# A change to a kernel

A Trainium2 kernel in raw Bass. Each change is traced through the code before it is run; then its result is given, and at the end why.

## The inputs

From the reference program:

~~~python
D_MODEL = 1024
BATCH = 1
SEQ = 256
DEPTH = 2
CHUNK = 64
N_MIXERS = 2
N_SSM_LAYERS = (DEPTH + N_MIXERS - 1) // N_MIXERS
N_ATTN_LAYERS = DEPTH // N_MIXERS
SSM_GROUP = 16
SSM_GROUPS = D_MODEL // SSM_GROUP
SSM_STATE = 64
DT_MIN = 1e-3
DT_MAX = 1e-1
DIFF_HEAD_DIM = 64
DIFF_HEADS = D_MODEL // (2 * DIFF_HEAD_DIM)
V_HEAD_DIM = 2 * DIFF_HEAD_DIM
ROPE_THETA = 10000.0
Q_BLOCK = 128
N_EXPERT_GROUPS = 4
EXPERTS_PER_GROUP = 8
TOP_K = 2
D_EXPERT = D_MODEL // 4
EPS = 1e-6
kernel_name = "hybrid_s5_diffattn_hiermoe_stream"
_drawn_inputs = setup_inputs
def setup_inputs(seed: int = 0) -> dict:
    key = jax.random.key(seed)
    ks = jax.random.split(key, 32)
    f32 = jnp.float32
    def nrm(k, shape, scale):
        return jax.random.normal(k, shape, f32) * scale
    NA, NB, L = N_SSM_LAYERS, N_ATTN_LAYERS, DEPTH
    G, P, HG = SSM_GROUPS, SSM_STATE, SSM_GROUP
    NG, NE, F = N_EXPERT_GROUPS, EXPERTS_PER_GROUP, D_EXPERT
    D = D_MODEL
    n_idx = jnp.arange(P, dtype=f32)
    return {
        'x': nrm(ks[0], (BATCH, SEQ, D), 1.0),
        'norm_mix_g': 1.0 + nrm(ks[1], (L, D), 0.02),
        'norm_ffn_g': 1.0 + nrm(ks[2], (L, D), 0.02),
        'final_norm_g': 1.0 + nrm(ks[3], (D,), 0.02),
        'ssm_w_in': nrm(ks[4], (NA, D, D), D ** -0.5),
        'ssm_lam_re': -0.5 + nrm(ks[5], (NA, G, P), 0.01),
        'ssm_lam_im': math.pi * n_idx + nrm(ks[6], (NA, G, P), 0.01),
        'ssm_log_dt': jax.random.uniform(ks[7], (NA, G), f32, math.log(DT_MIN), math.log(DT_MAX)),
        'ssm_b_re': nrm(ks[8], (NA, G, P, HG), (0.5 / HG) ** 0.5),
        'ssm_b_im': nrm(ks[9], (NA, G, P, HG), (0.5 / HG) ** 0.5),
        'ssm_c_re': nrm(ks[10], (NA, G, HG, P), (0.5 / P) ** 0.5),
        'ssm_c_im': nrm(ks[11], (NA, G, HG, P), (0.5 / P) ** 0.5),
        'ssm_d': nrm(ks[12], (NA, D), 1.0),
        'ssm_w_glu': nrm(ks[13], (NA, D, 2 * D), D ** -0.5),
        'attn_w_qkv': nrm(ks[14], (NB, D, 3 * D), D ** -0.5),
        'attn_lambda_q1': nrm(ks[15], (NB, DIFF_HEAD_DIM), 0.1),
        'attn_lambda_k1': nrm(ks[16], (NB, DIFF_HEAD_DIM), 0.1),
        'attn_lambda_q2': nrm(ks[17], (NB, DIFF_HEAD_DIM), 0.1),
        'attn_lambda_k2': nrm(ks[18], (NB, DIFF_HEAD_DIM), 0.1),
        'attn_subln_g': 1.0 + nrm(ks[19], (NB, V_HEAD_DIM), 0.02),
        'attn_w_o': nrm(ks[20], (NB, D, D), D ** -0.5),
        'moe_w_router_group': nrm(ks[21], (L, D, NG), D ** -0.5),
        'moe_b_router_group': nrm(ks[22], (L, NG), 0.01),
        'moe_w_router_expert': nrm(ks[23], (L, D, NG, NE), D ** -0.5),
        'moe_b_router_expert': nrm(ks[24], (L, NG, NE), 0.01),
        'moe_w_gate': nrm(ks[25], (L, NG, NE, D, F), D ** -0.5),
        'moe_w_up': nrm(ks[26], (L, NG, NE, D, F), D ** -0.5),
        'moe_w_down': nrm(ks[27], (L, NG, NE, F, D), F ** -0.5),
    }
def setup_inputs(seed=0):
    import zlib
    import numpy as np
    out = dict(_drawn_inputs(seed))
    spreads = {}
    factors = {'final_norm_g': 3.013, 'ssm_lam_re': 8.0, 'attn_subln_g': 3.108}
    for name, (base, spread) in spreads.items():
        noise = np.random.default_rng([zlib.crc32(name.encode()), seed]).standard_normal(out[name].shape)
        drawn = base * np.exp(spread * noise) if base else spread * noise
        out[name] = __import__('jax').numpy.asarray(drawn.astype(out[name].dtype))
    for name, factor in factors.items():
        out[name] = (out[name] * factor).astype(out[name].dtype)
    return out
~~~

## The kernel

This version passes the check below. Parts that the changes do not touch are left out, as marked.

~~~python
import math
from contextlib import ExitStack
import numpy as np
import concourse.bass as bass
from concourse import mybir
F32 = mybir.dt.float32
I32 = mybir.dt.int32
BF16 = mybir.dt.bfloat16
ALU = mybir.AluOpType
ACT = mybir.ActivationFunctionType
AX = mybir.AxisListType
P = 128
D = 1024
T = 256
TT = T // P
KD = D // P
EPS = 1e-6
SB = 4
M = T // SB
PAIRS = 32
PC = 32
OCT = 8
# ... lines 23 to 25 left out
NG, NE, FE = 4, 8, 256
E = NG * NE
# ... lines 28 to 31 left out
UNIT = 4096
UNITS = 6
NO = -1.0e30
C_ID = 0
# ... lines 36 to 44 left out
def constants():
# ... lines 46 to 54 left out
    cos, sin = np.cos(ang).astype(np.float32), np.sin(ang).astype(np.float32)
# ... lines 56 to 62 left out
def spread(ap, axis, n):
    a = ap.unsqueeze(axis)
    shape = list(a.shape)
    shape[axis] = n
    return a.to_broadcast(shape)
def build(nc, a, out):
    with ExitStack() as ctx:
# ... lines 70 to 72 left out
        def sem(name):
            return ctx.enter_context(nc.semaphore(name))
        ring = sb("ring", [P, UNITS, UNIT])
        x = sb("x", [P, TT, D])
        xr = sb("xr", [P, TT, KD, P])
        hT = sb("hT", [P, KD, T])
        gains = sb("gains", [P, 2, D])
        con = sb("con", [P, C_N])
        wr = sb("wr", [P, 2, KD, NG + E])
        rb = sb("rb", [P, 2, NG + E])
        small = sb("small", [P, 64])
        cum = [sb(f"cum{l}", [P, 17], I32) for l in range(2)]
        work = sb("work", [P, 18560])
        ps = ctx.enter_context(nc.psum_tensor("ps", [P, 8, 512], F32))
        ident = con[:, C_ID:C_ID + P]
        before = con[:, C_BEFORE:C_BEFORE + P]
        ones = con[:, C_ONES:C_ONES + P]
        def part(off, n):
# ... lines 91 to 116 stand in the diff
        W1T = pre[:, 2048:4096].rearrange("p (i r c) -> p i r c", i=2, r=OCT)
        Bn = pre[:, 4096:5120].rearrange("p (i r c) -> p i r c", i=2, r=PAIRS)
        Bb = pre[:, 5120:6144].rearrange("p (i r c) -> p i r c", i=2, r=PAIRS)
        Cn = pre[:, 6144:7168].rearrange("p (i c s) -> p i c s", i=2, c=KD)
        Cc = pre[:, 7168:8192].rearrange("p (i r c) -> p i r c", i=2, r=PAIRS)
# ... lines 122 to 131 stand in the diff
        o += 1024
        sel = part(o, 128).bitcast(BF16).rearrange("p (a s) -> p a s", a=TT)
        o += 128
        scw = part(o, 256).rearrange("p (a s) -> p a s", a=TT)
        o += 256
        sil = part(o, 256)
# ... lines 138 to 184 left out
        s_con, s_x, s_lam, s_bc, s_router, s_gain0, s_gain, s_att, s_wo = (
            sem(n) for n in ("con_in", "x_in", "lam_in", "bc_in", "router_in", "gain0_in", "gain_in", "att_in", "wo_in"))
        landed = [sem(f"landed{u}") for u in range(UNITS)]
        used = [sem(f"used{u}") for u in range(UNITS)]
        out_done = sem("out_done")
        dstep, pstep = sem("dve_steps"), sem("pool_steps")
        squares, var_ready, root_ready, normed = (sem(n) for n in ("squares", "var_ready", "root_ready", "normed"))
        hT_psum, hT_ready = sem("hT_psum"), sem("hT_ready")
        mixed = sem("mixed")
# ... lines 194 to 205 stand in the diff
        logits_done, gate_sub, gate_exp, mask_ready, pos_done, cum_ready = (
            sem(n) for n in ("logits_done", "gate_sub", "gate_exp", "mask_ready", "pos_done", "cum_ready"))
        sel_built, sel_ready, sw_turned, sw_ready, gathered, xg_ready = (
            sem(n) for n in ("sel_built", "sel_ready", "sw_turned", "sw_ready", "gathered", "xg_ready"))
        hidT_kept, down_ready, back_ready = sem("hidT_kept"), sem("down_ready"), sem("back_ready")
        gu_done, sil_ready, hid_ready, hid_turned, down_done, y_ready, scattered, x_added = (
            sem(n) for n in ("gu_done", "sil_ready", "hid_ready", "hid_turned", "down_done",
                             "y_ready", "scattered", "x_added"))
        qkv_done, qkv_kept, v_kept, qk_turned, qkT_ready = (
            sem(n) for n in ("qkv_done", "qkv_kept", "v_kept", "qk_turned", "qkT_ready"))
        lam_sum, lam_exp = sem("lam_sum"), sem("lam_exp")
        scores_done, peak_ready, exp_ready, att_ready, att_turned, attT_ready, av_done = (
            sem(n) for n in ("scores_done", "peak_ready", "exp_ready", "att_ready", "att_turned", "attT_ready", "av_done"))
        osq, ovar, oroot, o_ready, o_turned, oT_ready, wo_done = (
            sem(n) for n in ("osq", "ovar", "oroot", "o_ready", "o_turned", "oT_ready", "wo_done"))
        final_ready = sem("final_ready")
        win = [ring[:, u, :].rearrange("p (k n) -> p k n", k=KD) for u in range(UNITS)]
        gu = [ring[:, u, :].rearrange("p (e g k f) -> p e g k f", e=QE, g=2, k=2) for u in range(4)]
        dn = [ring[:, 4 + u, :].rearrange("p (e n) -> p e n", e=QE) for u in range(2)]
        def qround(l, q):
            return l * (NQ + 1) + 1 + q
        MOST = 2 * MAXPASS * NQ
        def passes_of(eng, l, q):
            return (eng.value_load(cum[l][0:1, bass.ds(q + NQ, 1)], min_val=0, max_val=MOST),
# ... lines 230 to 258 stand in the diff
                    w = a[name][l].rearrange("g e r c -> (g e) (r c)")
                    return w[bass.ds(q * QE, QE), :]
                base = l + 1 + before_q
                for u in range(4):
                    sp.wait_ge(used[u], base)
                    for g, name in enumerate(("moe_w_gate", "moe_w_up")):
                        src = experts(name).rearrange("e (p n) -> p e n", p=P)[:, :, 512 * u:512 * u + 512]
                        sp.dma_start(gu[u][:, :, g, :, :].rearrange("p e k f -> p e (k f)"), src).then_inc(landed[u], 16)
                for u in range(2):
                    sp.wait_ge(used[4 + u], base)
                    src = experts("moe_w_down").rearrange("e (k p n) -> p k e n", k=2, p=P)
                    for half in range(2):
                        sp.dma_start(dn[u][:, 2 * half:2 * half + 2, :],
                                     src[:, u, 2 * half:2 * half + 2, :]).then_inc(landed[4 + u], 16)
            for l in range(2):
                before_q = 0 if l == 0 else total
                quartet(l, 0)
                if l == 0:
                    sp.wait_ge(g_ready, 64)
                    sp.wait_ge(mixed, 4)
                    sp.dma_start(wo, a["attn_w_o"][0].rearrange("(k p) n -> p k n", p=P)).then_inc(s_wo, 16)
                sp.wait_ge(cum_ready, l + 1)
# ... lines 281 to 284 left out
                if l == 0:
                    for u in range(UNITS):
                        sp.wait_ge(used[u], total + 1)
                        columns(u, a["attn_w_qkv"][0], 512 * u, True)
            for tt in range(TT):
                sp.wait_ge(final_ready, tt + 1)
                sp.dma_start(out[0, tt * P:(tt + 1) * P, :], xr[:, tt, :, :].rearrange("p k q -> p (k q)")).then_inc(out_done, 16)
            sp.wait_ge(out_done, 32)
        @block.gpsimd
        def _(pool):
            def gain(i, src):
                pool.dma_start(gains[:, i % 2, :], src.partition_broadcast(P)).then_inc(s_gain, 16)
            def pool_link(ins, n):
# ... lines 298 to 312 stand in the diff
                pw = lambda i: spread(Pw[:, i, 1:5, pr].rearrange("p j r -> p r j"), 3, 16)
                cc = lambda i: spread(Cc[:, i, pr, :], 2, SB)
                for i in range(2):
                    pool.tensor_tensor(v4(t3), pw(0 if i == 0 else 2), cc(0), ALU.mult).then_inc(pstep, 1)
                    pool_link(pool.tensor_tensor(v4(t4), pw(1 if i == 0 else 0), cc(1), ALU.mult), n + 2)
                    for g in range(2):
                        h = slice(64 * g, 64 * g + 64)
                        dst = W2[h, i, pr, :].rearrange("p r (s c) -> p r s c", s=SB)[:, :, :, 16 * g:16 * g + 16]
                        ins = pool.tensor_tensor(dst, v4(t3)[h], v4(t4)[h], ALU.subtract)
                        if g == 0:
                            ins.then_inc(pstep, 1)
# ... lines 324 to 329 stand in the diff
                    pool.tensor_tensor(xr[:], xr[:], parts[i], ALU.subtract).then_inc(rest_ready, 1)
            split(0)
            for i, g in ((2, a["norm_mix_g"][1]), (3, a["norm_ffn_g"][1]), (4, a["final_norm_g"])):
                pool.wait_ge(s_gain, 16 * (i - 1))
                pool.wait_ge(normed, 2 * (i - 1))
                if i == 4:
# ... lines 336 to 338 left out
            pool.wait_ge(s_gain, 64)
        @block.scalar
        def _(act):
            def dma(dst, src, s):
                act.dma_start(dst, src).then_inc(s, 16)
            dma(lam[:, 0, :], a["ssm_lam_re"][0].rearrange("(r g) p -> r (g p)", g=2), s_lam)
# ... lines 345 to 358 stand in the diff
                                   accum_out=small[:, 8 + tt:9 + tt]).then_inc(squares, 1)
                act.wait_ge(var_ready, i + 1)
                act.activation(small[:, 12:14], small[:, 10:12], ACT.Sqrt).then_inc(root_ready, 1)
                if i < 4:
                    act.wait_ge(hT_psum, i + 1)
                    for b in range(4):
                        act.copy(hT[:, 2 * b:2 * b + 2, :].rearrange("p k t -> p (k t)"), ps[:, b, :]).then_inc(hT_ready, 1)
            act.wait_ge(s_x, 16)
            norm(0)
            act.wait_ge(s_lam, 64)
            act.activation(small[0:32, 2:4], small[0:32, 0:2], ACT.Exp).then_inc(dt_ready, 1)
            act.wait_ge(er_ready, 1)
            act.activation(lam[:, 4, :], lam[:, 2, :], ACT.Exp).then_inc(sin_ready, 1)
            act.wait_ge(arg_ready, 1)
            act.activation(lam[:, 5, :], lam[:, 5, :], ACT.Sin).then_inc(sin_ready, 1)
            act.activation(lam[:, 6, :], lam[:, 6, :], ACT.Sin).then_inc(sin_ready, 1)
# ... lines 375 to 410 stand in the diff
                    quad, s = n // 4, n % 4
                    src = ps[32 * s:32 * s + 32, b, :].rearrange("p (c a m) -> p c a m", c=2, a=4)[:, :, quad, :]
                    dst = gT[32 * quad:32 * quad + 32, 2 * b:2 * b + 2, :].rearrange("p c (m s) -> p c m s", s=SB)[:, :, :, s]
                    act.activation(dst, src, ACT.Gelu_apprx_tanh).then_inc(g_ready, 1)
            for n in range(4):
# ... lines 416 to 419 left out
            def moe(l):
                act.wait_ge(logits_turned, l + 1)
                act.copy(lgT[0:NG + E, :], ps[0:NG + E, 4, 0:T]).then_inc(logits_kept, 1)
                act.copy(parts[0], xr[:]).then_inc(part_ready, 1)
# ... lines 424 to 427 left out
                for i in range(2):
                    act.wait_ge(rest_ready, 2 * l + i + 1)
                    act.copy(parts[i + 1], xr[:]).then_inc(part_ready, 1)
                act.wait_ge(cum_ready, l + 1)
                with act.Fori(0, NQ) as q:
                    n0, passes = passes_of(act, l, q)
                    with act.Fori(0, passes) as p:
                        n = n0 + p
                        act.wait_ge(sw_turned, n + 1)
                        act.copy(kept[:, bass.ds(p, 1), 256:512].rearrange("p n c -> p (n c)"), ps[:, 3, 0:256]).then_inc(sw_ready, 1)
                        act.wait_ge(gathered, 2 * n + 2)
                        act.copy(xg[:, 4:8, :].rearrange("p k s -> p (k s)"), ps[:, 1, :]).then_inc(xg_ready, 1)
                        act.wait_ge(gu_done, n + 1)
                        act.activation(sil, ps[:, 2, 0:256], ACT.Silu).then_inc(sil_ready, 1)
                    with act.Fori(0, passes) as p:
# ... lines 443 to 445 left out
                        act.copy(swT, kept[:, bass.ds(p, 1), 256:512].rearrange("p n c -> p (n c)")).then_inc(back_ready, 1)
                        act.wait_ge(down_done, n + 2)
                        act.copy(yy[:, 0:512], ps[:, 4, :]).then_inc(y_ready, 1)
                total = passes_through(act, l)
                act.wait_ge(x_added, 2 * total + 2)
# ... lines 451 to 467 left out
            def soft(g):
                b, _, heads, sbank, _, _, _ = groups[g]
                keys = P * (b + 1)
                row = soft_row[:, g % 2, :]
# ... lines 472 to 529 left out
        def _(dve):
            count = [0]
            def link(ins):
                count[0] += 1
                ins.then_inc(dstep, 1)
                dve.wait_ge(dstep, count[0])
            TTo, TS, STT, RED = dve.tensor_tensor, dve.tensor_scalar, dve.scalar_tensor_tensor, dve.tensor_reduce
            def norm(i):
                dve.wait_ge(squares, 2 * i + 2)
                TS(small[:, 10:12], small[:, 8:10], 1.0 / D, EPS, ALU.mult, ALU.add).then_inc(var_ready, 1)
# ... lines 540 to 544 left out
                    dve.wait_ge(s_gain, 16 * i)
                for tt in range(TT):
                    if i < 4:
                        STT(xr[:, tt, :, :], x[:, tt, :].rearrange("p (q k) -> p k q", k=KD), small[:, 14 + tt:15 + tt],
                            gains[:, i % 2, :].rearrange("p (q k) -> p k q", k=KD), ALU.mult, ALU.mult).then_inc(normed, 1)
# ... lines 550 to 556 stand in the diff
            V = lambda n: lam2[:, n, :]
            dve.wait_ge(dt_ready, 1)
            dtb = spread(small[0:32, 2:4], 2, 64)
            two = lambda v: v.rearrange("p (g c) -> p g c", g=2)
            TTo(two(L(2)), two(L(0)), dtb, ALU.mult).then_inc(er_ready, 1)
            link(TTo(two(L(3)), two(L(1)), dtb, ALU.mult))
# ... lines 563 to 575 left out
            dve.sem_inc(arg_ready, 1)
# ... lines 577 to 583 left out
            link(TS(V(3), V(1), -1.0, None, ALU.add))
            link(TTo(V(4), V(3), L(0), ALU.mult))
            link(TTo(V(5), V(2), L(1), ALU.mult))
            link(TTo(V(4), V(4), V(5), ALU.add))
            link(TTo(V(5), V(2), L(0), ALU.mult))
            link(TTo(V(6), V(3), L(1), ALU.mult))
# ... lines 590 to 622 stand in the diff
            for i in range(2):
                TTo(r16(t1), Bn[:, i, :, :], spread(sc2[:, 0, :], 2, 16), ALU.mult)
                link(TTo(r16(t2), Bn[:, 1 - i, :, :], spread(sc2[:, 1, :], 2, 16), ALU.mult))
# ... lines 626 to 641 stand in the diff
                if o >= 1:
                    dve.wait_ge(w1_turned, o)
                for i in range(2):
                    TTo(v3(t1), pw(0), bb(i), ALU.mult)
                    link(TTo(v3(t2), pw(1), bb(1 - i), ALU.mult))
                    for g in range(2):
                        h = slice(64 * g, 64 * g + 64)
                        ins = TTo(W1[h, i, :, 1:4, 16 * g:16 * g + 16], v3(t1)[h], v3(t2)[h], ALU.add if i else ALU.subtract)
                        if g == 0:
                            ins.then_inc(dstep, 1)
# ... lines 652 to 671 stand in the diff
                link(TTo(sig[:, 1, :], ps[:, 4 + 2 * (n % 2), :], sig[:, 0, :], ALU.mult))
                TTo(x[:, tt, 512 * c:512 * c + 512], x[:, tt, 512 * c:512 * c + 512], sig[:, 1, :], ALU.add).then_inc(mixed, 1)
            def first_best(dst, v, n, best, tmp, least):
                link(RED(best, v, AX.X, ALU.max))
                link(TTo(tmp, v, spread(best, 2, n), ALU.is_equal))
                link(STT(tmp, tmp, -16.0, spread(con[:, C_SLOT:C_SLOT + n], 1, TT), ALU.mult, ALU.add))
                link(RED(least, tmp, AX.X, ALU.min))
                link(TTo(dst, tmp, spread(least, 2, n), ALU.is_equal))
            def moe(l):
# ... lines 681 to 683 left out
                dve.wait_ge(s_router, 128)
# ... lines 685 to 688 left out
                TTo(r(8, 4), gl, spread(c2(0), 2, NG), ALU.subtract).then_inc(gate_sub, 1)
# ... lines 690 to 706 left out
                TTo(r(128, 8), r(64, 8), spread(c2(0), 2, NE), ALU.subtract).then_inc(gate_sub, 1)
# ... lines 708 to 796 left out
            def rotate(tt, c):
# ... lines 798 to 805 left out
                src = ps[:, c if tt == 0 else c % 2, :].rearrange("p (h n) -> p h n", h=8)
# ... lines 807 to 812 left out
            def peak(g):
                b, _, heads, sbank, _, _, _ = groups[g]
                keys = P * (b + 1)
                row = soft_row[:, g % 2, :]
# ... lines 817 to 823 left out
            def combine(g):
                b, _, heads, _, _, _, _ = groups[g]
                keys = P * (b + 1)
                row = soft_row[:, g % 2, :]
# ... lines 828 to 840 left out
            def norm_o(b):
# ... lines 842 to 851 left out
                TTo(hv, hv, spread(subg, 1, H), ALU.mult).then_inc(o_ready, 1)
# ... lines 853 to 884 left out
        def _(pe):
            mm = pe.matmul
            def turn(i):
                pe.wait_ge(normed, 2 * i + 2)
                for k in range(KD):
                    for tt in range(TT):
                        ins = pe.transpose(ps[:, k // 2, 256 * (k % 2) + P * tt:256 * (k % 2) + P * tt + P], xr[:, tt, k, :], ident)
                ins.then_inc(hT_psum, 1)
            for first in (down_done, scattered):
# ... lines 894 to 903 stand in the diff
                for c in range(KD):
                    for g in range(2):
# ... lines 906 to 915 stand in the diff
                ins.then_inc(u_done, 1)
# ... lines 917 to 929 stand in the diff
                    for r in range(OCT):
# ... lines 931 to 966 stand in the diff
                    pe.wait_ge(mixed, n - 1)
                for half in range(2):
                    u = 2 + 2 * half + c
                    pe.wait_ge(landed[u], 32)
                    for k in range(KD):
# ... lines 972 to 979 left out
                if n == 3:
                    pe.wait_ge(glu_done, 4)
                    for u in (4, 5):
                        pe.sem_inc(used[u], 1)
            def moe(l):
                pe.wait_ge(hT_ready, 8 * (l + 1))
                pe.wait_ge(s_router, 128)
# ... lines 987 to 998 left out
                mm(ps[:, 5, 192:224], ones, msk[:, 1, :], start=False, stop=True).then_inc(pos_done, 1)
                pe.wait_ge(cum_ready, l + 1)
                pe.wait_ge(part_ready, 3 * l + 3)
                with pe.Fori(0, NQ) as q:
                    n0, passes = passes_of(pe, l, q)
                    rounds = (q + (qround(l, 0) + 1)) * 32
                    with pe.Fori(0, passes) as p:
                        n = n0 + p
                        pe.wait_ge(sel_ready, 2 * (n + q) + (2 * (NQ + 1) * l + 3))
# ... lines 1008 to 1202 left out
~~~

## The check

Each version is built for the chip and then run in the instruction-level simulator with its race detector on. The run must end, and the outputs must be finite and agree with the reference within bounds. A version can fail by a data race, a semaphore race, a deadlock, NaN or inf, wrong values, a read of memory that it has not written, or a refusal by the build. The simulator fills memory that was never written with NaN and refuses most reads of bytes that still belong to an earlier tile. The race detector takes semaphore waits and drains, with what follows from them, as order. Queue order serves between TensorE's matmuls and transposes, except in the row-tile case below; on another engine it does not order a compute instruction's write after an earlier compute instruction's read, whatever the distance. It also counts as data races, when nothing orders them, two engines on one PSUM bank and 32-partition quadrant, reads included; two matmuls from different row tiles of one tiling mode into one bank and quadrant; and two Pool instructions in which different Q7 cores both read or both write the same 16 partitions, the cores being counted from each operand's start partition. A wait on an engine's compute instruction covers its earlier compute instructions. Most reads of SBUF or PSUM bytes last written under another tensor's name are refused, padding included.

## Change 1, to the kernel above

~~~diff
--- before.py
+++ after.py
@@ -91,26 +91,26 @@
             return work[:, off:off + n]
         Fw = part(0, 4096).rearrange("p (r c) -> p r c", r=PAIRS)
         W2 = part(4096, 8192).rearrange("p (i r c) -> p i r c", i=2, r=PAIRS)
-        X = part(12288, (M + 1) * 64).rearrange("p (m i r) -> p m i r", i=2, r=PAIRS)
-        o = 12288 + (M + 1) * 64
+        X = part(12288, 64 * M).rearrange("p (o i r m) -> p o i r m", o=PAIRS // OCT, i=2, r=OCT)
+        o = 12288 + 64 * M
         Pw = part(o, 3 * 5 * PAIRS).rearrange("p (i j r) -> p i j r", i=3, j=5)
         o += 480
-        LB = part(o, 64).rearrange("p (i r) -> p i r", i=2)
-        o += 64
-        LA = part(o, 64).rearrange("p (i r) -> p i r", i=2)
-        o += 64
         sc2 = part(o, 64).rearrange("p (i r) -> p i r", i=2)
         o += 64
         dcol = part(o, 8)
         o += 8
+        turns = part(o, 576).rearrange("p (i n r) -> p i n r", i=2, n=9)
+        o += 576
+        turns8 = part(o, 512).rearrange("p (i n r) -> p i n r", i=2, n=8)
+        o += 512
+        turns2 = part(o, 128).rearrange("p (i n r) -> p i n r", i=2, n=2)
+        o += 128
         skip = part(o, 256).rearrange("p (q c) -> p q c", q=KD)
-        o += 256
-        step = part(o, 256).rearrange("p (n i r) -> p n i r", n=4, i=2)
         o += 256
         drep = part(o, 128)
         o += 128
         assert o <= 18560
-        U4 = hT[:].rearrange("p k t -> p (k t)").rearrange("p (r m) -> p r m", r=PAIRS)
+        U4 = gains[:].rearrange("p a n -> p (a n)").rearrange("p (r m) -> p r m", r=PAIRS)
         gT = xr[:].rearrange("p a k q -> p (a k q)").rearrange("p (c t) -> p c t", c=KD)
         pre = ring[:, 3:6, :].rearrange("p u n -> p (u n)")
         W1 = pre[:, 0:2048].rearrange("p (i r j c) -> p i r j c", i=2, r=OCT, j=SB)
@@ -122,10 +122,14 @@
         Cb = pre[:, 8192:10240].rearrange("p (i r c) -> p i r c", i=2, r=PAIRS)
         t1 = pre[:, 10240:10752]
         t2 = pre[:, 10752:11264]
+        table = ring[:, 2, :].rearrange("p (i r m) -> p i r m", i=2, r=PAIRS)
         lam = pre[0:32, 11264:12288].rearrange("p (n c) -> p n c", c=P)
         lam2 = work[0:32, 12352:13376].rearrange("p (n c) -> p n c", c=P)
         t3 = xr[:, 0, 0:4, :].rearrange("p k q -> p (k q)")
         t4 = xr[:, 0, 4:8, :].rearrange("p k q -> p (k q)")
+        decay = ([pre[:, 6144 + 512 * n:6656 + 512 * n] for n in range(2)] +
+                 [xr[:, 1, 4 * n:4 * n + 4, :].rearrange("p k q -> p (k q)") for n in range(2)])
+        rot1, rot2 = pre[:, 4096:5120], pre[:, 11264:12288]
         sig = part(12288, 1024).rearrange("p (n c) -> p n c", n=2)
         o = 0
         xg = part(o, 1024).rearrange("p (k s) -> p k s", k=KD)
@@ -194,12 +198,12 @@
         dt_ready, er_ready, arg_ready, sin_ready = (sem(n) for n in ("dt_ready", "er_ready", "arg_ready", "sin_ready"))
         lam_ready, lam_psum, c_psum, c_ready = (sem(n) for n in ("lam_ready", "lam_psum", "c_psum", "c_ready"))
         cleared = sem("cleared")
-        u_done, u4_act, u4_dve = sem("u_done"), sem("u4_act"), sem("u4_dve")
+        u_done, u4_ready = sem("u_done"), sem("u4_ready")
         w1_ready, w2_ready, w1_turned, w1T_ready = (sem(n) for n in ("w1_ready", "w2_ready", "w1_turned", "w1T_ready"))
         part_ready, rest_ready = sem("part_ready"), sem("rest_ready")
         k_done, k_ready, f_ready, v_done, v_ready = (sem(n) for n in ("k_done", "k_ready", "f_ready", "v_done", "v_ready"))
         bbar_ready, pow_ready, w1_first = sem("bbar_ready"), sem("pow_ready"), sem("w1_first")
-        drep_ready, prod_a, prod_b, summed, state = (sem(n) for n in ("drep_ready", "prod_a", "prod_b", "summed", "state"))
+        turns_ready, table_ready, decay_ready, state = (sem(n) for n in ("turns_ready", "table_ready", "decay_ready", "state"))
         y_done, g_ready = sem("y_done"), sem("g_ready")
         glu_done, sig_ready, glu_prod = sem("glu_done"), sem("sig_ready"), sem("glu_prod")
         logits_turned, logits_kept = sem("logits_turned"), sem("logits_kept")
@@ -230,29 +234,44 @@
                     eng.value_load(cum[l][0:1, bass.ds(q, 1)], min_val=1, max_val=MAXPASS))
         def passes_through(eng, l):
             return eng.value_load(cum[l][0:1, 2 * NQ:2 * NQ + 1], min_val=0, max_val=MOST)
-        def stack(copy, n):
+        def stack(copy, half, n):
             quad, j = n // 4, n % 4
-            ups = ps[:, 0:4, :].rearrange("p b n -> p (b n)").rearrange("p (c m s) -> p c m s", c=KD, s=SB)
-            dst = U4[32 * j:32 * j + 32, :, :].rearrange("p (c a) m -> p c a m", a=4)[:, :, quad, :]
+            ups = ps[:, 2 * half:2 * half + 2, :].rearrange("p b n -> p (b n)").rearrange("p (c m s) -> p c m s", c=KD // 2, s=SB)
+            dst = U4[32 * j:32 * j + 32, :, :].rearrange("p (c a) m -> p c a m", a=4)[:, 4 * half:4 * half + 4, quad, :]
             return copy(dst, ups[32 * quad:32 * quad + 32, :, :, SB - 1 - j])
+        def table_of(o):
+            pr = slice(OCT * o, OCT * o + OCT)
+            high = lambda i: spread(turns8[:, i, :, pr].rearrange("p n r -> p r n"), 3, 8)
+            low = lambda i: spread(turns[:, i, 0:8, pr].rearrange("p n r -> p r n"), 2, 8)
+            place = lambda i: table[:, i, pr, :].rearrange("p r (h l) -> p r h l", h=8)
+            return high, low, place
         block = ctx.enter_context(nc.Block())
         @block.sync
         def _(sp):
+            sp.dma_start(x[:], a["x"].rearrange("b (a p) d -> p (b a) d", p=P)).then_inc(s_x, 16)
             sp.dma_start(con[:], a["con"]).then_inc(s_con, 16)
-            sp.dma_start(x[:], a["x"].rearrange("b (a p) d -> p (b a) d", p=P)).then_inc(s_x, 16)
             def columns(u, w, c0, kp):
                 src = w.rearrange("(p k) n -> p k n" if kp else "(k p) n -> p k n", k=KD)
                 for half in range(2):
                     sp.dma_start(win[u][:, 4 * half:4 * half + 4, :],
                                  src[:, 4 * half:4 * half + 4, c0:c0 + 512]).then_inc(landed[u], 16)
             sp.dma_start(gains[:, 0, :], a["norm_mix_g"][0].partition_broadcast(P)).then_inc(s_gain0, 16)
-            for u in range(2):
-                columns(u, a["ssm_w_in"][0], 512 * u, True)
-            columns(2, a["ssm_w_glu"][0], 0, False)
+            columns(0, a["ssm_w_in"][0], 0, True)
+            for i, n in enumerate(("re", "im")):
+                sp.dma_start(Bn[:, i, :, :], a["ssm_b_" + n][0].rearrange("(r g) p h -> (g p) r h", g=2)).then_inc(s_bc, 16)
+                sp.dma_start(Cn[:, i, :, :], a["ssm_c_" + n][0].rearrange("(c g) h p -> (g h) c p", g=8)).then_inc(s_bc, 16)
+            columns(1, a["ssm_w_in"][0], 512, True)
+            for l in range(2):
+                sp.dma_start(wr[:, l, :, 0:NG], a["moe_w_router_group"][l].rearrange("(p k) n -> p k n", k=KD)).then_inc(s_router, 16)
+                sp.dma_start(wr[:, l, :, NG:], a["moe_w_router_expert"][l].rearrange("(p k) g e -> p k (g e)", k=KD)).then_inc(s_router, 16)
+                sp.dma_start(rb[:, l, 0:NG], a["moe_b_router_group"][l].partition_broadcast(P)).then_inc(s_router, 16)
+                sp.dma_start(rb[:, l, NG:], a["moe_b_router_expert"][l].rearrange("g e -> (g e)").partition_broadcast(P)).then_inc(s_router, 16)
             sp.wait_ge(v_done, 8)
             sp.wait_ge(w1T_ready, 16)
             sp.wait_ge(k_done, 4)
-            for u in range(3, 6):
+            columns(3, a["ssm_w_glu"][0], 512, False)
+            sp.wait_ge(state, 4)
+            for u in (2, 4, 5):
                 columns(u, a["ssm_w_glu"][0], 512 * (u - 2), False)
             def quartet(l, q):
                 def experts(name):
@@ -298,15 +317,16 @@
                 ins.then_inc(pstep, 1)
                 pool.wait_ge(pstep, n)
             pool.memset(part(0, 12288), 0.0).then_inc(cleared, 1)
-            pool.memset(X[:, 0, :, :], 0.0).then_inc(cleared, 1)
             pool.memset(pre[:, 8192:10240], 0.0).then_inc(cleared, 1)
             pool.memset(pre[:, 0:2048], 0.0).then_inc(cleared, 1)
-            gain(1, a["norm_ffn_g"][0])
-            pool.wait_ge(cleared, 4)
+            pool.wait_ge(cleared, 3)
             pool.wait_ge(hT_psum, 1)
             pool.wait_ge(pow_ready, 1)
             pool.wait_ge(c_ready, 2)
+            for v in decay:
+                pool.memset(v.rearrange("p (r m) -> p r m", r=OCT)[:, :, 0:1], 0.0).then_inc(cleared, 1)
             v4 = lambda v: v.rearrange("p (r j c) -> p r j c", r=OCT, j=SB)
+            v8 = lambda v: v.rearrange("p (r h l) -> p r h l", r=OCT, h=8)
             n = 0
             for o in range(PAIRS // OCT):
                 pr = slice(OCT * o, OCT * o + OCT)
@@ -324,6 +344,17 @@
                     pool_link(ins, n + 4)
                     n += 4
                 pool.sem_inc(w2_ready, 1)
+                if o >= 2:
+                    pool.wait_ge(turns_ready, 1)
+                    high, low, place = table_of(o)
+                    for i, op in enumerate((ALU.subtract, ALU.add)):
+                        pool.tensor_tensor(v8(t3), high(0), low(i), ALU.mult).then_inc(pstep, 1)
+                        pool_link(pool.tensor_tensor(v8(t4), high(1), low(1 - i), ALU.mult), n + 2)
+                        pool_link(pool.tensor_tensor(place(i), v8(t3), v8(t4), op), n + 3)
+                        n += 3
+                    pool.sem_inc(table_ready, 1)
+            pool.wait_ge(y_done, PAIRS)
+            gain(1, a["norm_ffn_g"][0])
             def split(l):
                 for i in range(2):
                     pool.wait_ge(part_ready, 3 * l + i + 1)
@@ -345,14 +376,6 @@
             dma(lam[:, 1, :], a["ssm_lam_im"][0].rearrange("(r g) p -> r (g p)", g=2), s_lam)
             dma(small[0:32, 0:2], a["ssm_log_dt"][0].rearrange("(r g) -> r g", g=2), s_lam)
             dma(drep[0:8, :], a["ssm_d"][0].rearrange("(c p) -> c p", p=P), s_lam)
-            for i, n in enumerate(("re", "im")):
-                dma(Bn[:, i, :, :], a["ssm_b_" + n][0].rearrange("(r g) p h -> (g p) r h", g=2), s_bc)
-                dma(Cn[:, i, :, :], a["ssm_c_" + n][0].rearrange("(c g) h p -> (g h) c p", g=8), s_bc)
-            for l in range(2):
-                dma(wr[:, l, :, 0:NG], a["moe_w_router_group"][l].rearrange("(p k) n -> p k n", k=KD), s_router)
-                dma(wr[:, l, :, NG:], a["moe_w_router_expert"][l].rearrange("(p k) g e -> p k (g e)", k=KD), s_router)
-                dma(rb[:, l, 0:NG], a["moe_b_router_group"][l].partition_broadcast(P), s_router)
-                dma(rb[:, l, NG:], a["moe_b_router_expert"][l].rearrange("g e -> (g e)").partition_broadcast(P), s_router)
             def norm(i):
                 for tt in range(TT):
                     act.activation(xr[:, tt, :, :].rearrange("p k q -> p (k q)"), x[:, tt, :], ACT.Square,
@@ -375,36 +398,42 @@
             act.wait_ge(c_psum, 1)
             for i in range(2):
                 act.copy(Cc[:, i, :, :].rearrange("p r c -> p (r c)"), ps[:, 4 + i, :]).then_inc(c_ready, 1)
-            act.wait_ge(u_done, 8)
-            for n in range(8):
-                stack(act.copy, n).then_inc(u4_act, 1)
-            act.wait_ge(bbar_ready, 1)
-            act.wait_ge(cleared, 4)
+            act.wait_ge(lam_psum, 8)
             for o in range(PAIRS // OCT):
-                if o >= 1:
-                    act.wait_ge(w1_turned, o)
-                    act.wait_ge(k_done, o)
+                act.copy(decay[o].rearrange("p (r m) -> p r m", r=OCT)[:, :, 1:M],
+                         spread(ps[:, 6, 128 + OCT * o:128 + OCT * o + OCT], 2, M - 1)).then_inc(decay_ready, 1)
+            def first(o):
                 for i in range(2):
                     for g in range(2):
                         h = slice(64 * g, 64 * g + 64)
                         act.copy(W1[h, i, :, 0, 16 * g:16 * g + 16], Bb[h, i, OCT * o:OCT * o + OCT, :]).then_inc(w1_first, 1)
+            act.wait_ge(u_done, 4)
+            act.wait_ge(normed, 2)
+            for n in range(16):
+                stack(act.copy, 0, n).then_inc(u4_ready, 1)
+            act.wait_ge(bbar_ready, 1)
+            act.wait_ge(cleared, 3)
+            first(0)
+            act.wait_ge(u_done, 8)
+            for n in range(16):
+                stack(act.copy, 1, n).then_inc(u4_ready, 1)
+            for o in range(PAIRS // OCT):
                 act.wait_ge(w1_turned, o + 1)
                 if o >= 1:
                     act.wait_ge(v_done, 2 * o)
                 for b in range(4):
                     act.copy(W1T[:, b // 2, 4 * (b % 2):4 * (b % 2) + 4, :].rearrange("p r c -> p (r c)"),
                              ps[:, b, :]).then_inc(w1T_ready, 1)
-                act.wait_ge(v_done, 2 * o + 2)
-                for b in range(2):
-                    src = ps[:, 4 + b, :].rearrange("p (r i m) -> p m i r", r=4, i=2)
-                    for i in range(2):
-                        act.copy(X[:, 1:M + 1, i, OCT * o + 4 * b:OCT * o + 4 * b + 4], src[:, :, i, :]).then_inc(v_ready, 1)
+                if o + 1 < PAIRS // OCT:
+                    act.wait_ge(k_done, o + 1)
+                    first(o + 1)
             act.wait_ge(k_ready, 1)
             for j in range(SB):
                 for r in range(4):
                     kps = ps[32 * r:32 * r + 32, 6:8, :].rearrange("p b n -> p (b n)").rearrange("p (q n) -> p q n", q=KD)
                     dst = Fw[32 * j:32 * j + 32, :, :].rearrange("p (q a) n -> p q a n", a=4)[:, :, r, 32 * (3 - j):P]
                     act.copy(dst, kps[:, :, 0:32 * (j + 1)]).then_inc(f_ready, 1)
+            act.wait_ge(table_ready, 4)
             for b in range(4):
                 act.wait_ge(y_done, 8 * b + 8)
                 for n in range(16):
@@ -550,7 +579,7 @@
                     else:
                         STT(xr[:, tt, :, :].rearrange("p k q -> p (k q)"), x[:, tt, :], small[:, 14 + tt:15 + tt],
                             gains[:, i % 2, :], ALU.mult, ALU.mult).then_inc(final_ready, 1)
-            for first in (state, x_added, x_added, y_ready, sel_ready, hidT_kept):
+            for first in (x_added, x_added, y_ready, sel_ready, hidT_kept):
                 dve.sem_inc(first, 1)
             norm(0)
             L = lambda n: lam[:, n, :]
@@ -590,33 +619,47 @@
             link(TTo(V(5), V(5), V(6), ALU.subtract))
             link(TTo(V(3), V(4), V(0), ALU.mult))
             link(TTo(V(4), V(5), V(0), ALU.mult))
+            link(TTo(V(7), L(4), L(4), ALU.mult))
+            link(TTo(V(7), V(7), V(7), ALU.mult))
             dve.sem_inc(lam_ready, 1)
-            dve.wait_ge(lam_psum, 5)
-            TP = ps[:, 6, 0:128].rearrange("p (n r) -> p n r", n=4)
+            dve.wait_ge(lam_psum, 8)
+            TP = ps[:, 6, 0:224].rearrange("p (n r) -> p n r", n=7)
             dve.memset(Pw[:, 0, 0, :], 1.0)
             dve.memset(Pw[:, 1:3, 0, :], 0.0)
+            dve.memset(turns[:, 0, 0, :], 1.0)
+            dve.memset(turns[:, 1, 0, :], 0.0)
+            dve.memset(turns8[:, 0, 0, :], 1.0)
+            dve.memset(turns8[:, 1, 0, :], 0.0)
+            dve.memset(X[:].rearrange("p o i r m -> p (o i r) m")[:, :, 0:1], 0.0)
             dve.tensor_copy(Pw[:, 0, 1, :], TP[:, 0, :])
             dve.tensor_copy(Pw[:, 1, 1, :], TP[:, 1, :])
+            dve.tensor_copy(turns2[:, :, 0, :], TP[:, 5:7, :])
             dve.tensor_copy(sc2[:], TP[:, 2:4, :])
-            link(dve.tensor_copy(dcol, ps[:, 6, 128:136]))
+            link(dve.tensor_copy(dcol, ps[:, 6, 224:232]))
             TTo(skip, spread(con[:, C_SKIP:C_SKIP + PC], 1, KD), spread(dcol, 2, PC), ALU.mult)
-            sq = step[:, :, :, :].rearrange("p n i r -> p (n i) r")
-            def cmul(lo, n, by, base):
-                r = lambda i: Pw[:, i, base:base + n, :]
-                b = lambda i: spread(Pw[:, i, by, :], 1, n)
-                TTo(sq[:, 0:n, :], r(0), b(0), ALU.mult)
-                link(TTo(sq[:, 2:2 + n, :], r(1), b(1), ALU.mult))
-                link(TTo(Pw[:, 0, lo:lo + n, :], sq[:, 0:n, :], sq[:, 2:2 + n, :], ALU.subtract))
-                TTo(sq[:, 0:n, :], r(0), b(1), ALU.mult)
-                link(TTo(sq[:, 2:2 + n, :], r(1), b(0), ALU.mult))
-                link(TTo(Pw[:, 1, lo:lo + n, :], sq[:, 0:n, :], sq[:, 2:2 + n, :], ALU.add))
-            cmul(2, 1, 1, 1)
-            cmul(3, 2, 2, 1)
+            def cmul(dst, n, v, w):
+                s = [t1[:, 128 * k:128 * k + 32 * n].rearrange("p (n r) -> p n r", n=n) for k in range(4)]
+                TTo(s[0], v(0), w(0), ALU.mult)
+                TTo(s[1], v(1), w(1), ALU.mult)
+                TTo(s[2], v(0), w(1), ALU.mult)
+                link(TTo(s[3], v(1), w(0), ALU.mult))
+                TTo(dst(0), s[0], s[1], ALU.subtract)
+                link(TTo(dst(1), s[2], s[3], ALU.add))
+            def powers(table, lo, n, by, base):
+                cmul(lambda i: table[:, i, lo:lo + n, :], n,
+                     lambda i: table[:, i, base:base + n, :], lambda i: spread(table[:, i, by, :], 1, n))
+            def to_one(table, n):
+                s = [t[:, 0:32 * n].rearrange("p (n r) -> p n r", n=n) for t in (t1, t2)]
+                v = [table[:, i, 1:n + 1, :] for i in range(2)]
+                TTo(s[0], v[0], v[0], ALU.mult)
+                link(TTo(s[1], v[1], v[1], ALU.mult))
+                link(TTo(s[0], s[0], s[1], ALU.add))
+                link(TS(s[0], s[0], -0.5, 1.5, ALU.mult, ALU.add))
+                TTo(v[0], v[0], s[0], ALU.mult)
+                link(TTo(v[1], v[1], s[0], ALU.mult))
+            powers(Pw, 2, 1, 1, 1)
+            powers(Pw, 3, 2, 2, 1)
             link(TS(Pw[:, 2, 1:5, :], Pw[:, 1, 1:5, :], -1.0, None, ALU.mult))
-            dve.tensor_copy(LA[:, 0, :], Pw[:, 0, 4, :])
-            dve.tensor_copy(LA[:, 1, :], Pw[:, 0, 4, :])
-            dve.tensor_copy(LB[:, 0, :], Pw[:, 2, 4, :])
-            link(dve.tensor_copy(LB[:, 1, :], Pw[:, 1, 4, :]))
             dve.sem_inc(pow_ready, 1)
             dve.wait_ge(s_bc, 64)
             r16 = lambda v: v.rearrange("p (r c) -> p r c", r=PAIRS)
@@ -626,16 +669,13 @@
                 link(TTo(Bb[:, i, :, :], r16(t1), r16(t2), ALU.add if i else ALU.subtract))
             dve.sem_inc(bbar_ready, 1)
             dve.wait_ge(c_ready, 2)
-            dve.wait_ge(cleared, 4)
+            dve.wait_ge(cleared, 3)
             for g in range(2):
                 h = slice(64 * g, 64 * g + 64)
                 dve.tensor_copy(Cb[h, 0, :, 16 * g:16 * g + 16], Cc[h, 0, :, :])
                 link(TS(Cb[h, 1, :, 16 * g:16 * g + 16], Cc[h, 1, :, :], -1.0, None, ALU.mult))
-            dve.wait_ge(u_done, 8)
-            for n in range(8, 16):
-                stack(dve.tensor_copy, n).then_inc(u4_dve, 1)
             v3 = lambda v: v[:, 0:OCT * 48].rearrange("p (r j c) -> p r j c", r=OCT, j=3)
-            for o in range(PAIRS // OCT):
+            def weights(o):
                 pr = slice(OCT * o, OCT * o + OCT)
                 pw = lambda i: spread(Pw[:, i, 1:4, pr].rearrange("p j r -> p r j"), 3, 16)
                 bb = lambda i: spread(Bb[:, i, pr, :], 2, 3)
@@ -652,20 +692,67 @@
                             count[0] += 1
                     link(ins)
                 dve.sem_inc(w1_ready, 1)
+            weights(0)
+            cmul(lambda i: turns2[:, i, 1:2, :], 1, lambda i: turns2[:, i, 0:1, :], lambda i: turns2[:, i, 0:1, :])
+            cmul(lambda i: turns[:, i, 1:2, :], 1, lambda i: turns2[:, i, 1:2, :], lambda i: turns2[:, i, 1:2, :])
+            to_one(turns, 1)
+            powers(turns, 2, 1, 1, 1)
+            powers(turns, 3, 2, 2, 1)
+            powers(turns, 5, 4, 4, 1)
+            to_one(turns, 8)
+            dve.tensor_copy(turns8[:, 0, 1, :], turns[:, 0, 8, :])
+            link(dve.tensor_copy(turns8[:, 1, 1, :], turns[:, 1, 8, :]))
+            powers(turns8, 2, 1, 1, 1)
+            powers(turns8, 3, 2, 2, 1)
+            powers(turns8, 5, 3, 4, 1)
+            to_one(turns8, 7)
+            dve.sem_inc(turns_ready, 1)
+            v8 = lambda v: v.rearrange("p (r h l) -> p r h l", r=OCT, h=8)
+            for o in range(2):
+                high, low, place = table_of(o)
+                for i, op in enumerate((ALU.subtract, ALU.add)):
+                    TTo(v8(t1), high(0), low(i), ALU.mult)
+                    link(TTo(v8(t2), high(1), low(1 - i), ALU.mult))
+                    link(TTo(place(i), v8(t1), v8(t2), op))
+                dve.sem_inc(table_ready, 1)
+            def states(o):
+                pr = slice(OCT * o, OCT * o + OCT)
+                dve.wait_ge(v_done, 2 * o + 2)
+                dve.wait_ge(table_ready, 4 if o >= 2 else 2)
+                v = ps[:, 4:6, :].rearrange("p b n -> p (b n)").rearrange("p (r i m) -> p i r m", r=OCT, i=2)[:, :, :, 0:M - 1]
+                z = X[:, o, :, :, 1:M]
+                cos = spread(table[:, 0, pr, 1:M], 1, 2)
+                sin = table[:, 1, pr, 1:M]
+                r1, r2 = (b.rearrange("p (i r m) -> p i r m", i=2, r=OCT)[:, :, :, 1:M] for b in (rot1, rot2))
+                TTo(z, v, cos, ALU.mult)
+                TTo(r1[:, 0], v[:, 1], sin, ALU.mult)
+                link(TTo(r1[:, 1], v[:, 0], sin, ALU.mult))
+                dve.sem_inc(v_ready, 1)
+                TTo(z[:, 0], z[:, 0], r1[:, 0], ALU.add)
+                link(TTo(z[:, 1], z[:, 1], r1[:, 1], ALU.subtract))
+                if o == 0:
+                    dve.wait_ge(decay_ready, 4)
+                    dve.wait_ge(cleared, 7)
+                for i in range(2):
+                    lane = X[:, o, i, :, :].rearrange("p r m -> p (r m)")
+                    ins = dve.tensor_tensor_scan(lane, decay[o], lane, 0.0, ALU.mult, ALU.add)
+                    if i == 0:
+                        ins.then_inc(dstep, 1)
+                        count[0] += 1
+                link(ins)
+                TTo(r2, z, cos, ALU.mult)
+                TTo(r1[:, 0], z[:, 1], sin, ALU.mult)
+                link(TTo(r1[:, 1], z[:, 0], sin, ALU.mult))
+                TTo(z[:, 0], r2[:, 0], r1[:, 0], ALU.subtract)
+                link(TTo(z[:, 1], r2[:, 1], r1[:, 1], ALU.add))
+                dve.sem_inc(state, 1)
+            for o in range(3):
+                weights(o + 1)
+                states(o)
             dve.wait_ge(k_done, 4)
             taps = ps[:, 6:8, :].rearrange("p b n -> p (b n)").rearrange("p (q n) -> p q n", q=KD)[:, :, 0:PC]
             TTo(taps, taps, skip, ALU.add).then_inc(k_ready, 1)
-            dve.wait_ge(v_ready, 16)
-            for m in range(M):
-                dve.wait_ge(state, m + 1)
-                TTo(step[:, 0, :, :], LA[:], X[:, m, :, :], ALU.mult).then_inc(prod_a, 1)
-                TTo(step[:, 1, 0, :], LB[:, 0, :], X[:, m, 1, :], ALU.mult).then_inc(prod_b, 1)
-                TTo(step[:, 1, 1, :], LB[:, 1, :], X[:, m, 0, :], ALU.mult).then_inc(prod_b, 1)
-                dve.wait_ge(prod_a, m + 1)
-                TTo(step[:, 2, :, :], step[:, 0, :, :], X[:, m + 1, :, :], ALU.add).then_inc(summed, 1)
-                dve.wait_ge(prod_b, 2 * m + 2)
-                dve.wait_ge(summed, m + 1)
-                TTo(X[:, m + 1, :, :], step[:, 2, :, :], step[:, 1, :, :], ALU.add).then_inc(state, 1)
+            states(3)
             for n in range(4):
                 tt, c = n // 2, n % 2
                 dve.wait_ge(sig_ready, n + 1)
@@ -894,10 +981,6 @@
                 pe.sem_inc(first, 1)
             pe.wait_ge(s_con, 16)
             turn(0)
-            pe.wait_ge(lam_ready, 1)
-            for n, v in enumerate((1, 2, 3, 4)):
-                pe.transpose(ps[:, 6, 32 * n:32 * n + 32], lam2[:, v, :], ident[0:32, 0:32]).then_inc(lam_psum, 1)
-            pe.transpose(ps[:, 6, 128:136], drep[0:8, :], ident[0:8, 0:8]).then_inc(lam_psum, 1)
             pe.wait_ge(s_bc, 64)
             idg = ident.rearrange("p (r g h) -> p r g h", g=2, h=16)
             for i in range(2):
@@ -906,10 +989,16 @@
                         ins = mm(ps[64 * g:64 * g + 64, 4 + i, 64 * c:64 * c + 64], Cn[:, i, c, :], idg[:, :, g, :],
                                  start=True, stop=True)
             ins.then_inc(c_psum, 1)
-            pe.wait_ge(hT_ready, 4)
             for c in range(KD):
                 if c % 4 == 0:
                     pe.wait_ge(landed[c // 4], 32)
+                if c == 0:
+                    pe.wait_ge(hT_ready, 4)
+                if c == 3:
+                    pe.wait_ge(lam_ready, 1)
+                    for n, row in enumerate([lam2[:, v, :] for v in (1, 2, 3, 4, 7)] + [lam[:, v, :] for v in (5, 6)]):
+                        pe.transpose(ps[:, 6, 32 * n:32 * n + 32], row, ident[0:32, 0:32]).then_inc(lam_psum, 1)
+                    pe.transpose(ps[:, 6, 224:232], drep[0:8, :], ident[0:8, 0:8]).then_inc(lam_psum, 1)
                 for k in range(KD):
                     ins = mm(ps[:, c // 2, 256 * (c % 2):256 * (c % 2) + 256], win[c // 4][:, k, P * (c % 4):P * (c % 4) + P],
                              hT[:, k, :], start=(k == 0), stop=(k == KD - 1))
@@ -917,13 +1006,23 @@
             pe.wait_ge(u_done, 8)
             for u in range(2):
                 pe.sem_inc(used[u], 1)
+            def taps(o):
+                pe.wait_ge(w2_ready, o + 1)
+                for r in range(OCT):
+                    pair = OCT * o + r
+                    q = slice(32 * (pair % 4), 32 * (pair % 4) + 32)
+                    at0 = P * (pair // 4 % 4)
+                    for lo, hi, tap in ((0, PC, Cb), (PC, P, W2)):
+                        for i in range(2):
+                            ins = mm(ps[q, 6 + pair // 16, at0 + lo:at0 + hi], W1[:, i, r, 0, :], tap[:, i, pair, 0:hi - lo],
+                                     start=(i == 0), stop=(i == 1))
+                ins.then_inc(k_done, 1)
             for o in range(PAIRS // OCT):
                 pe.wait_ge(w1_ready, o + 1)
                 pe.wait_ge(w1_first, 4 * o + 4)
                 if o == 0:
-                    pe.wait_ge(u4_act, 8)
-                    pe.wait_ge(u4_dve, 8)
-                    pe.wait_ge(c_ready, 2)
+                    taps(0)
+                    pe.wait_ge(u4_ready, 32)
                 else:
                     pe.wait_ge(w1T_ready, 4 * o)
                 for i in range(2):
@@ -931,36 +1030,29 @@
                         ins = pe.transpose(ps[:, 2 * i + r // 4, P * (r % 4):P * (r % 4) + P],
                                            W1[:, i, r, :, :].rearrange("p j c -> p (j c)"), ident)
                 ins.then_inc(w1_turned, 1)
+                if o >= 1:
+                    taps(o)
+                if o >= 1:
+                    pe.wait_ge(v_ready, o)
+                pe.wait_ge(w1T_ready, 4 * o + 4)
                 for r in range(OCT):
-                    if r % 4 == 0 and o >= 1:
-                        pe.wait_ge(v_ready, 4 * o)
-                    if r == 0:
-                        pe.wait_ge(w1T_ready, 4 * o + 4)
                     for i in range(2):
                         ins = mm(ps[:, 4 + r // 4, P * (r % 4) + 64 * i:P * (r % 4) + 64 * i + 64], W1T[:, i, r, :],
                                  U4[:, OCT * o + r, :], start=True, stop=True)
                     if r % 4 == 3:
                         ins.then_inc(v_done, 1)
-                pe.wait_ge(w2_ready, o + 1)
-                for r in range(OCT):
-                    pair = OCT * o + r
-                    q = slice(32 * (pair % 4), 32 * (pair % 4) + 32)
-                    at0 = P * (pair // 4 % 4)
-                    for lo, hi, taps in ((0, PC, Cb), (PC, P, W2)):
-                        for i in range(2):
-                            ins = mm(ps[q, 6 + pair // 16, at0 + lo:at0 + hi], W1[:, i, r, 0, :], taps[:, i, pair, 0:hi - lo],
-                                     start=(i == 0), stop=(i == 1))
-                ins.then_inc(k_done, 1)
             def y(pair):
                 return ps[:, pair // 8, 64 * (pair % 8):64 * (pair % 8) + 64]
             pe.wait_ge(f_ready, 16)
-            for r in range(PAIRS):
-                mm(y(r), Fw[:, r, :], U4[:, r, :], start=(r % 8 == 0), stop=False, skip_group_check=True)
-            pe.wait_ge(state, M + 1)
-            for r in range(PAIRS):
-                for i in range(2):
-                    ins = mm(y(r), W2[:, i, r, :], X[:, 0:M, i, r], start=False, stop=(i == 1), skip_group_check=True)
-                ins.then_inc(y_done, 1)
+            for o in range(4):
+                for r in range(OCT * o, OCT * o + OCT):
+                    mm(y(r), Fw[:, r, :], U4[:, r, :], start=(r % 8 == 0), stop=False, skip_group_check=True)
+                pe.wait_ge(state, o + 1)
+                for r in range(OCT):
+                    for i in range(2):
+                        ins = mm(y(OCT * o + r), W2[:, i, OCT * o + r, :], X[:, o, i, r, :], start=False, stop=(i == 1),
+                                 skip_group_check=True)
+                    ins.then_inc(y_done, 1)
             for n in range(4):
                 tt, c = n // 2, n % 2
                 if n >= 2:
~~~

### Trace

1. Hunks in order.
- Layout: `X` becomes (o,i,r,m); `turns`, `turns8`, `turns2` replace `LA`, `LB`, `step`; `U4` moves from `hT` to `gains`.
- `table` = ring unit 2; `decay` = `pre[6144:7168]` and `xr[:,1]`; `rot1` = `pre[4096:5120]`, `rot2` = `pre[11264:12288]`.
- Semaphores `u4_ready`, `turns_ready`, `table_ready`, `decay_ready`.
- `stack` split in halves; `table_of`.
- SP: `Bn`/`Cn`/router DMAs move here; GLU units 2, 4, 5 wait on `state` 4.
- Pool: decay memsets, table octets 2 and 3, `gain(1)` after `y_done` 32.
- ACT: decay copies from bank 6, `first`, all stack copies, `table_ready` 4.
- DVE: powers, table octets 0 and 1, `states` with a scan, `state` counting 4.
- PE: 8 transposes into bank 6 at c == 3, `taps(0)` early, y per octet.

2. Space. `work`: 16384+480+64+8+576+512+128+256+128 = 18536 <= 18560. No allocation grows.

3. Does stacking into `U4` (`gains`) hit readers of `gains`? DVE reads `gains[:,0]` in norm(0); ACT waits `normed` 2. `gain(1)` writes `gains[:,1]` after `y_done` 32; PE's last `U4` read precedes that in matmul order. The later loop waits `s_gain` 16*(i-1), after gain 1. Closed by `pool.wait_ge(y_done, PAIRS)`.

4. `decay[0..1]` alias `Cn`, read by PE before `c_psum`. ACT waits `c_psum` 1; Pool waits `c_ready` 2, which follows it. `decay[2..3]` alias `xr[:,1]`, read by `turn(0)` before `c_psum` and `hT_psum`. Pool writes column 0, ACT columns 1..63, disjoint bytes. DVE reads after `decay_ready` 4 and `cleared` 7 (3+4 memsets). The earlier `cleared` 3 waits: the four later increments are issued after Pool's own `wait_ge(cleared, 3)`, so only the first three memsets can meet them.

5. Bank 6, two readers. PE writes columns 0..231 with eight `lam_psum` increments. ACT: `act.wait_ge(lam_psum, 8)`, then copies from `ps[:, 6, 128 + OCT * o:...]`, all 128 partitions. DVE: `dve.wait_ge(lam_psum, 8)`, memsets, then `tensor_copy(Pw[:, 0, 1, :], TP[:, 0, :])`, `TP[:, 1]`, `TP[:, 5:7]`, `TP[:, 2:4]`, `ps[:, 6, 224:232]`, also 128 partitions. Is either read ordered after the other?
- DVE waits before its reads: `dt_ready`, the left-out lam stage waits, `dstep`, `lam_psum`. All of those ACT increments precede the decay copies; `decay_ready` is waited on only in `states(0)`, much later.
- ACT waits before its copies: `er_ready`, `arg_ready`, `c_psum`, `lam_psum`. `lam_psum` implies `lam_ready`, which DVE raises before its bank reads. No `pow_ready` or `bbar_ready` wait comes until after the decay copies.
Both start from the same signal with no edge between them. The columns differ (128..159 against 0..127 and 160..231), but the Trainium skill page "PSUM — Partial Sum Buffer" states that two engines on one bank and quadrant collide, read against read and disjoint columns included, and the check counts it. This is an unordered pair on every schedule: a data race on bank 6.

6. PE progress to that point. c == 3 waits `lam_ready`; DVE needs only ACT's exp/sin stage, which ACT runs after norm(0) and before `c_psum`. `c_psum` needs `s_bc` 64 from SP, unguarded DMAs. No cycle blocks step 5 from being reached.

7. Moved DMAs on SP. `landed[0]` two DMAs, wait 32; `s_bc` four, wait 64; `s_router` eight, wait 128. Full counts in each case. `Bn`, `Cn` are outside the Pool memset ranges 0:2048 and 8192:10240.

8. Stack half 0 reads banks 0-1 after `u_done` 4 (c = 0..3 write banks 0, 1); PE then writes banks 2, 3 for c = 4..7. Different banks. Shapes: dst [32,4,64], src [32,4,64]. `u4_ready` 32 guards the W1 transposes into banks 0-3.

9. `taps(0)` writes bank 6: ordered after DVE reads through `w1_ready` 1, after ACT decay reads through `w1_first` 4, a later ACT instruction. It reads `Cb`, written by DVE before `weights(0)`, covered by `w1_ready`. W2 by `w2_ready` 1.

10. W1 reuse. `first(o+1)` waits `w1_turned` o+1 and `k_done` o+1. `weights(o)` waits `w1_turned` o and writes j 1:4 while taps read j 0. Trip o = 1 on PE: `w1_ready` 2 comes from `weights(1)`, run before `states(0)`; `v_ready` 1 from `states(0)` needs `v_done` 2 and `table_ready` 2. No cycle through o = 3; `k_done` 4 precedes `states(3)`.

11. `table_ready` has two producers: DVE twice, Pool twice. `states(0)` waits 2, after DVE's own two increments in program order, while Pool's increments may also arrive. A count of 2 may be met by mixed increments: a possible semaphore race, met later than step 5. The data for octets 0, 1 is DVE's own and linked.

12. Banks 4-5: the V matmuls at o = 0 no longer wait `c_ready`, but `w1T_ready` 4 is a later ACT instruction. For o >= 1, `v_ready` o follows a linked read. `sem_inc(v_ready)` follows the `dstep` wait on the third op, which covers the two earlier ones.

13. Scratch. `rot1` aliases `Bn`, last read by DVE with links. `rot2` aliases `lam` on partitions 0..31, read by PE before `lam_psum` 8, which DVE waited on. `t3`/`t4` alias `gT`; ACT's new `table_ready` 4 orders the Gelu writes after Pool's last use. `gT` over `decay[2..3]`: `y_done` 8 implies `state` 1; b = 0 writes c 0..1 (xr[:,0]), b = 2 writes c 4..5 = `decay[2]` after `state` 3, b = 3 after `state` 4. Each is ordered.

14. GLU loads. Unit 3 (`pre[0:4096]`) after `v_done` 8, `k_done` 4; units 2, 4, 5 after `state` 4. Does unit 5 cover `Cb`, read by taps? `k_done` 4 is already waited on. Safe by the SP waits.

15. Scan. `X` column 0 memset to 0, decay column 0 zero resets each lane; operands are all SBUF from partition 0. `to_one(turns, 8)` uses 256 of 512 scratch, `cmul` n = 4 uses 128 per slot. `sig` over `X` is written after the GLU matmuls; its waits are in lines left out.

16. Ranking. Step 5 is certain on every schedule and comes early, right after `lam_psum` reaches 8: ACT decay copies and DVE `TP` copies read bank 6 with nothing between them. Step 11 is possible only and later. The forecast is a data race as a PSUM bank conflict.

Verdict before the run: it fails with a data race (chance of passing: 5 in 100).

### Result

The version failed with a data race.

~~~text
PsumBankConflict: PSUM bank conflict (core 0): Activation READ(ps) and the earlier DVE READ(ps) both use PSUM bank 6, partitions 0-31, and nothing orders them: the earlier instruction is DVE instruction #43 and engine Activation is only synchronized with DVE instructions through #31.
Prior Instruction I-1120 : DVE TensorCopy out=[dt.float32@work_set+16928:[[18560, 128], [1, 8]]] in=[dt.float32@ps_set+3296:[[4096, 128], [1, 8]]]  update:S[dve_steps]++1
Current Instruction I-474 : ACT TensorCopy wait:S[lam_psum]>=8 out=[dt.float32@ring_set+18433:[[24576, 128], [64, 8], [1, 63]]] in=[dt.float32@ps_set+3200:[[4096, 128], [1, 8], [0, 63]]]  update:S[decay_ready]++1
~~~

## Trying a fix

Step 5 found it: offsets 3200 and 3296 are bank 6's columns 128 (ACT `decay[0]`) and 224 (DVE #43, `dcol`). ACT needs DVE's `pow_ready`, raised after that linked copy. Step 11's `table_ready` wait is dropped too for octets 0 and 1: DVE's own linked tables need no wait.

~~~diff
--- before.py
+++ after.py
@@ -400,4 +400,5 @@
                 act.copy(Cc[:, i, :, :].rearrange("p r c -> p (r c)"), ps[:, 4 + i, :]).then_inc(c_ready, 1)
             act.wait_ge(lam_psum, 8)
+            act.wait_ge(pow_ready, 1)
             for o in range(PAIRS // OCT):
                 act.copy(decay[o].rearrange("p (r m) -> p r m", r=OCT)[:, :, 1:M],
@@ -719,5 +720,6 @@
                 pr = slice(OCT * o, OCT * o + OCT)
                 dve.wait_ge(v_done, 2 * o + 2)
-                dve.wait_ge(table_ready, 4 if o >= 2 else 2)
+                if o >= 2:
+                    dve.wait_ge(table_ready, 4)
                 v = ps[:, 4:6, :].rearrange("p b n -> p (b n)").rearrange("p (r i m) -> p i r m", r=OCT, i=2)[:, :, :, 0:M - 1]
                 z = X[:, o, :, :, 1:M]
~~~

`pow_ready` follows the linked `dcol` copy, so every DVE read of bank 6 precedes ACT's. Between `lam_psum` 8 and `pow_ready` DVE waits only on itself, so no cycle forms. Octets 0 and 1 rest on DVE's own links, and 4 counts every `table_ready` increment. Left-out lines and values after the scan remain the risk; a pass is likely. Chance of passing: 82 in 100.

The patched version passed the check.

The run confirms that the check passes with both hunks in; no chip ran the patched version. The `pow_ready` wait cures the fault and keeps the change, but it lasts past the `dcol` copy through the powers, so the decay copies and the ScalarE work behind them also wait for that stage. One sentence of the try goes too far: the `taps` add on VectorE reads bank 6 after ACT's decay copies, ordered behind them by `w1_first` 4 and `k_done` 4. `dve.wait_ge(decay_ready, 4)` before the `TP` copies would also order the pair. The `table_ready` hunk was not tested alone, so no run shows its need.

## Why change 1 failed

The deciding rule comes from the check, and the Trainium skill page "PSUM — Partial Sum Buffer" agrees: two engines on one bank and quadrant collide, read against read too. That page reports status 1004 and mostly wrong read data, so on a chip either read can return wrong data when the two overlap. Before the change, VectorE alone read bank 6 at this stage, in the printed lines.

The trace in hindsight. The forecast was right, and step 5 decided it; its columns recount correctly, as does the 18536 of step 2. The second suspicion, in step 11, was left open: the patched version drops that wait for octets 0 and 1. No table data hung on that wait, since VectorE's own linked writes had already supplied both octets and its own two increments already met the count. The suspicion was not sound: Pool's increments wait on nothing of VectorE's later than `turns_ready`, so they are ordered neither after that wait nor after VectorE's own two increments, but those two come before the wait on the same engine and meet its count whether or not Pool's have arrived. Steps 3, 5 and 15 leaned partly on left-out lines: the gain loop, VectorE's lam-stage waits, where the message bears step 5 out by saying that nothing orders the two reads, and the `sig` waits.

To carry over. When a change adds an access, even a read, to a PSUM bank and quadrant that another engine also accesses, check that a wait orders the two; release by the same producer semaphore does not. Disjoint columns do not separate them; a different bank, a different quadrant or an ordering wait does.
